# A change to a kernel

A Trainium2 kernel in Tile for eight cores. Each change is traced through the code before it is run; then its result is given, and at the end why.

## The reference

~~~python
import math
import jax, jax.numpy as jnp
from jax import lax
import numpy as np
D_MODEL = 1024
BATCH = 1
SEQ = 256
DEPTH = 2
HEAD_DIM = 64
N_HEADS = D_MODEL // HEAD_DIM
H_DSA = N_HEADS // 2
H_FOX = N_HEADS - H_DSA
D_LATENT = D_MODEL // 8
H_IDX = 8
D_IDX = 64
TOPK_MAX = 256
Q_BLOCK = 128
D_FF = ((8 * D_MODEL // 3 + 127) // 128) * 128
N_BUCKETS = 32
MAX_DISTANCE = 128
EPS = 1e-6
NEG = -1e30
kernel_name = 'hybrid_dsa_fox_macaron'
def rms_norm(x, g):
    xf = x.astype(jnp.float32)
    y = xf * lax.rsqrt(jnp.mean(xf * xf, axis=-1, keepdims=True) + EPS)
    return (y * g.astype(jnp.float32)).astype(x.dtype)
def swiglu(x, w_gate, w_up, w_down):
    return (jax.nn.silu(x @ w_gate) * (x @ w_up)) @ w_down
def t5_bucket(dist):
    n = jnp.maximum(dist, 0)
    max_exact = N_BUCKETS // 2
    nf = jnp.maximum(n, 1).astype(jnp.float32)
    large = max_exact + (jnp.log(nf / max_exact) / math.log(MAX_DISTANCE / max_exact)
                         * (N_BUCKETS - max_exact)).astype(jnp.int32)
    large = jnp.minimum(large, N_BUCKETS - 1)
    return jnp.where(n < max_exact, n, large)
def to_blocks(a):
    b, s = a.shape[:2]
    return jnp.moveaxis(a.reshape((b, s // Q_BLOCK, Q_BLOCK) + a.shape[2:]), 1, 0)
def from_blocks(a):
    nb, b, qb = a.shape[:3]
    return jnp.moveaxis(a, 0, 1).reshape((b, nb * qb) + a.shape[3:])
def dsa_attention(q, c_kv, q_idx, k_idx, w_idx, w_uk, w_uv, rel_bias):
    b, s = q.shape[:2]
    k_sel = min(TOPK_MAX, s // 4)
    q_lat = jnp.einsum('bshd,chd->bshc', q, w_uk)
    key_pos = jnp.arange(s)
    def block(args):
        blk, ql, qi, wi = args
        t = blk * Q_BLOCK + jnp.arange(Q_BLOCK)
        rel = jnp.einsum('bqhd,bsd->bqhs', qi, k_idx).astype(jnp.float32) * (D_IDX ** -0.5)
        score = jnp.einsum('bqh,bqhs->bqs', wi.astype(jnp.float32) * (H_IDX ** -0.5), jax.nn.relu(rel))
        score = jnp.where(key_pos[None, None, :] <= t[None, :, None], score, NEG)
        _, idx = lax.top_k(score, k_sel)
        c_sel = jax.vmap(lambda cb, ib: cb[ib])(c_kv, idx)
        dist = t[None, :, None] - idx
        bias = jnp.moveaxis(rel_bias[t5_bucket(dist)], -1, 2)
        logits = (jnp.einsum('bqhc,bqkc->bqhk', ql, c_sel).astype(jnp.float32) * (HEAD_DIM ** -0.5)
                  + bias.astype(jnp.float32))
        logits = jnp.where((dist >= 0)[:, :, None, :], logits, NEG)
        p = jax.nn.softmax(logits, axis=-1).astype(c_kv.dtype)
        return jnp.einsum('bqhk,bqkc->bqhc', p, c_sel)
    nb = s // Q_BLOCK
    o_lat = from_blocks(lax.map(block, (jnp.arange(nb), to_blocks(q_lat), to_blocks(q_idx), to_blocks(w_idx))))
    return jnp.einsum('bshc,chd->bshd', o_lat, w_uv)
def fox_attention(q, k, v, log_f):
    b, s = q.shape[:2]
    cum = jnp.cumsum(log_f, axis=1)
    cum_k = jnp.moveaxis(cum, 1, 2)
    key_pos = jnp.arange(s)
    def block(args):
        blk, qb, cq = args
        t = blk * Q_BLOCK + jnp.arange(Q_BLOCK)
        logits = (jnp.einsum('bqhd,bshd->bhqs', qb, k).astype(jnp.float32) * (HEAD_DIM ** -0.5)
                  + jnp.moveaxis(cq, 1, 2)[..., None] - cum_k[:, :, None, :])
        logits = jnp.where(key_pos[None, None, None, :] <= t[None, None, :, None], logits, NEG)
        p = jax.nn.softmax(logits, axis=-1).astype(v.dtype)
        return jnp.einsum('bhqs,bshd->bqhd', p, v)
    nb = s // Q_BLOCK
    return from_blocks(lax.map(block, (jnp.arange(nb), to_blocks(q), to_blocks(cum))))
def token_mixing(h, w_in, b_forget, g_ckv, w_uk, w_uv, w_out, rel_bias):
    b, s, _ = h.shape
    sizes = [H_DSA * HEAD_DIM, D_LATENT, H_IDX * D_IDX, D_IDX, H_IDX, 3 * H_FOX * HEAD_DIM, H_FOX]
    points = []
    acc = 0
    for sz in sizes[:-1]:
        acc += sz
        points.append(acc)
    proj = h @ w_in
    q_a, c_raw, q_i, k_i, w_i, qkv_f, f_logit = jnp.split(proj, points, axis=-1)
    q_a = q_a.reshape(b, s, H_DSA, HEAD_DIM)
    c_kv = rms_norm(c_raw, g_ckv)
    q_i = q_i.reshape(b, s, H_IDX, D_IDX)
    qkv_f = qkv_f.reshape(b, s, 3, H_FOX, HEAD_DIM)
    log_f = jax.nn.log_sigmoid(f_logit.astype(jnp.float32) + b_forget.astype(jnp.float32))
    o_a = dsa_attention(q_a, c_kv, q_i, k_i, w_i, w_uk, w_uv, rel_bias)
    o_f = fox_attention(qkv_f[:, :, 0], qkv_f[:, :, 1], qkv_f[:, :, 2], log_f)
    o = jnp.concatenate([o_a.reshape(b, s, H_DSA * HEAD_DIM), o_f.reshape(b, s, H_FOX * HEAD_DIM)], axis=-1)
    return o @ w_out
def setup_float32(seed: int = 0) -> dict:
    key = jax.random.key(0)
    ks = jax.random.split(key, 20)
    in_width = H_DSA * HEAD_DIM + D_LATENT + H_IDX * D_IDX + D_IDX + H_IDX + 3 * H_FOX * HEAD_DIM + H_FOX
    f32 = jnp.float32
    def nrm(k, shape, fan_in):
        return jax.random.normal(k, shape, f32) * (fan_in ** -0.5)
    def gain(k, shape):
        return 1.0 + 0.05 * jax.random.normal(k, shape, f32)
    return {
        'x': jax.random.normal(ks[0], (BATCH, SEQ, D_MODEL), f32),
        'ffn1_norm': gain(ks[1], (DEPTH, D_MODEL)),
        'ffn1_gate': nrm(ks[2], (DEPTH, D_MODEL, D_FF), D_MODEL),
        'ffn1_up': nrm(ks[3], (DEPTH, D_MODEL, D_FF), D_MODEL),
        'ffn1_down': nrm(ks[4], (DEPTH, D_FF, D_MODEL), D_FF),
        'mix_norm': gain(ks[5], (DEPTH, D_MODEL)),
        'w_in': nrm(ks[6], (DEPTH, D_MODEL, in_width), D_MODEL),
        'b_forget': 2.0 + 3.0 * jax.random.uniform(ks[7], (DEPTH, H_FOX), f32),
        'ckv_norm': gain(ks[8], (DEPTH, D_LATENT)),
        'w_uk': nrm(ks[9], (DEPTH, D_LATENT, H_DSA, HEAD_DIM), D_LATENT),
        'w_uv': nrm(ks[10], (DEPTH, D_LATENT, H_DSA, HEAD_DIM), D_LATENT),
        'w_out': nrm(ks[11], (DEPTH, D_MODEL, D_MODEL), D_MODEL),
        'ffn2_norm': gain(ks[12], (DEPTH, D_MODEL)),
        'ffn2_gate': nrm(ks[13], (DEPTH, D_MODEL, D_FF), D_MODEL),
        'ffn2_up': nrm(ks[14], (DEPTH, D_MODEL, D_FF), D_MODEL),
        'ffn2_down': nrm(ks[15], (DEPTH, D_FF, D_MODEL), D_FF),
        'rel_bias': 0.5 * jax.random.normal(ks[16], (N_BUCKETS, H_DSA), f32),
        'final_norm': gain(ks[17], (D_MODEL,)),
    }
def reference_float32(x, ffn1_norm, ffn1_gate, ffn1_up, ffn1_down, mix_norm, w_in, b_forget, ckv_norm,
              w_uk, w_uv, w_out, ffn2_norm, ffn2_gate, ffn2_up, ffn2_down, rel_bias, final_norm):
    h = x
    for l in range(DEPTH):
        h = h + 0.5 * swiglu(rms_norm(h, ffn1_norm[l]), ffn1_gate[l], ffn1_up[l], ffn1_down[l])
        h = h + token_mixing(rms_norm(h, mix_norm[l]), w_in[l], b_forget[l], ckv_norm[l],
                             w_uk[l], w_uv[l], w_out[l], rel_bias)
        h = h + 0.5 * swiglu(rms_norm(h, ffn2_norm[l]), ffn2_gate[l], ffn2_up[l], ffn2_down[l])
    return rms_norm(h, final_norm)
_drawn_inputs = setup_float32
def setup_float32(seed=0):
    import zlib
    import numpy as np
    out = dict(_drawn_inputs(seed))
    spreads = {}
    factors = {}
    for name, (base, spread) in spreads.items():
        noise = np.random.default_rng([zlib.crc32(name.encode()), seed]).standard_normal(out[name].shape)
        drawn = base * np.exp(spread * noise) if base else spread * noise
        out[name] = __import__('jax').numpy.asarray(drawn.astype(out[name].dtype))
    for name, factor in factors.items():
        out[name] = (out[name] * factor).astype(out[name].dtype)
    return out
def setup_inputs():
    return {k: jnp.asarray(v).astype(jnp.bfloat16) for k, v in setup_float32(0).items()}
def reference(**inputs):
    out = reference_float32(**{k: v.astype(jnp.float32) for k, v in inputs.items()})
    return jax.tree.map(lambda v: v.astype(jnp.bfloat16), out)
~~~

## The kernel

This version passes the check below. Parts that the changes do not touch are left out, as marked.

~~~python
import itertools
import math
import ml_dtypes
import numpy as np
import concourse.bass as bass
from concourse import mybir
dt = mybir.dt
ALU = mybir.AluOpType
ACT = mybir.ActivationFunctionType
AX = mybir.AxisListType
BF, F32 = dt.bfloat16, dt.float32
NCORE = 8
D = 1024
S = 256
L = 2
FF = 2816
FC = FF // NCORE
KC = D // 128
# ... lines 19 to 22 left out
GROUPS = [list(range(NCORE))]
# ... lines 24 to 33 left out
def _bucket(dist):
    n = np.maximum(dist, 0)
    nf = np.maximum(n, 1).astype(np.float32)
    large = 16 + (np.log(nf / np.float32(16)) / np.float32(math.log(128 / 16)) * np.float32(16)).astype(np.int32)
    return np.where(n < 16, n, np.minimum(large, 31))
def _tables():
    bf = ml_dtypes.bfloat16
    c128 = np.zeros((128, 512), np.float32)
    c128[:, 0:128] = np.eye(128)
    c128[:, 128:256] = 1.0
    q, s = np.arange(128)[:, None], np.arange(128)[None, :]
    c128[:, 256:384] = np.where(s <= q, 0.0, NEG)
# ... lines 46 to 55 stand in the diff
    onehot[_bucket(255 - j)[past], j[past]] = 1.0
# ... lines 57 to 63 stand in the diff
    return (a if hasattr(a, "tensor") else a[:]).tensor.name
TICK = 8192 / 2400
class _Plan:
    def __init__(self):
        self.free = {"PE": 0.0, "DVE": 0.0, "ACT": 0.0}
        self.dma = [(0.0, 0.0)]
        self.columns = {}
        self.quiet = set()
        self.at = {}
        self.last = None
        self.now = 0.0
    def ready(self, deps):
        return max((self.at.get(_key(d), math.inf) for d in deps), default=0.0)
# ... lines 77 to 86 left out
    def op(self, engine, out, reads, cost, latency, inst):
        start = max([self.free[engine]] + [self.at.get(_key(r), 0.0) for r in reads])
# ... lines 89 to 96 left out
        self.at[key] = max(self.at.get(key, 0.0), end + latency) if engine == "PE" else end + latency
        self.now = max(self.now, end)
        self.last = (inst, end)
class _Engine:
    def __init__(self, plan, name, engine):
        self.plan, self.name, self.engine = plan, name, engine
# ... lines 103 to 130 left out
def kernel(tc, ins, outs):
    nc = tc.nc
    x, out = ins["x"], outs[0]
    plan = _Plan()
    pe, ve, ac = (_Engine(plan, k, e) for k, e in (("PE", nc.tensor), ("DVE", nc.vector), ("ACT", nc.scalar)))
    po, sy = nc.gpsimd, nc.sync
    t128, tf32, tone, tmask = _tables()
    c128_d = nc.inline_tensor(t128, name="c128")
# ... lines 139 to 147 left out
    ):
        def ctile(shape, dtype, name, pool=cp):
            return pool.tile(shape, dtype, name=name, tag=name)
        def wk(shape, dtype, name, bufs=2):
            return kp.tile(shape, dtype, name=name, tag=name, bufs=bufs)
        free_banks = [(0.0, i) for i in range(7)]
        in_use = {}
        def bank(shape, dtype=F32):
            t_free, i = min(free_banks)
            free_banks.remove((t_free, i))
            t = pp.tile(shape, dtype, name=f"bank{i}", tag=f"bank{i}", bufs=1)
            plan.at[_key(t)] = t_free
            plan.free["PE"] = max(plan.free["PE"], t_free)
            in_use[id(t)] = (i, t)
            return t
        def release(*tiles):
            for t in tiles:
                free_banks.append((max(plan.free["DVE"], plan.free["ACT"]) + 0.1, in_use.pop(id(t))[0]))
        c128 = ctile([128, 512], BF, "c128")
        ac.engine.dma_start(out=c128[:], in_=c128_d[:, :])
        ident, ones, maskf, selT = c128[:, 0:128], c128[:, 128:256], c128[:, 256:384], c128[0:16, 384:512]
        xt = [ctile([128, D], BF, f"xt{X}") for X in range(2)]
        for X in range(2):
            sy.dma_start(out=xt[X][:], in_=x[0, X * 128 : X * 128 + 128, :])
        zeros = ctile([128, 128], BF, "zeros")
        ve.engine.memset(zeros[:], 0.0)
        graw = ctile([56, 128], BF, "graw")
        for i, n in enumerate(("ffn1_norm", "mix_norm", "ffn2_norm")):
            ac.engine.dma_start(out=graw[i * 16 : i * 16 + 16, :], in_=ins[n].rearrange("l (c p) -> (l c) p", p=128))
# ... lines 177 to 185 stand in the diff
        po.memset(epsc[:], 128 * EPS)
        po.memset(relw[:], 0.0)
        po.memset(relw[32:33, 120:128], 1.0)
        ac.engine.dma_start(out=relw[0:32, 120:128], in_=ins["rel_bias"][:, :])
        posone = ctile([1, 128], F32, "posone")
        po.memset(posone[:], 1.0)
        one8 = ctile([8, 1], F32, "one8")
# ... lines 193 to 200 left out
        def load(ns, tile, out_, in_):
            with nc.allow_non_contiguous_dma(reason="columns of a weight"):
                chunks.append((ns / 1e3, sy.dma_start(out=out_, in_=in_), _key(tile), part[0]))
            pending[_key(tile)] = pending.get(_key(tile), 0) + 1
            plan.at[_key(tile)] = math.inf
        def load_ffn(l, which):
            part[0] = l, which
            G = ctile([128, KC * FC + 32], BF, f"G{l}{which}", wp)
            U = ctile([128, KC * FC + 32], BF, f"U{l}{which}", wp)
            Dn = ctile([128, 3, D], BF, f"D{l}{which}", wp)
            po.memset(G[:, KC * FC:], 0.0)
            po.memset(U[:, KC * FC:], 0.0)
            for k in range(0, KC, 4):
                for t, n in ((G, "gate"), (U, "up")):
                    load(
# ... lines 216 to 219 left out
            dsrc = ins[f"ffn{which}_down"][l]
            load(795, Dn, Dn[:, 0, :], dsrc[0:128])
            load(795, Dn, Dn[:, 1, :], dsrc[128:256])
            load(596, Dn, Dn[0:96, 2, :], dsrc[256:352])
            return G, U, Dn
        def load_mix(l):
            part[0] = l, "proj"
            W = {}
            w = ins["w_in"][l].rearrange("(c p) f -> p c f", p=128)
            for n, width in (("qi", 512), ("kw", 72), ("a", 128), ("c", 128), ("g", 192)):
                W[n] = ctile([128, KC, width], BF, f"W{n}{l}", wp)
            po.memset(W["c"][:, :, 0:64], 0.0)
            ukr = ctile([128, 128], BF, f"ukr{l}", wp)
            po.memset(ukr[:, 64:128], 0.0)
            load(91, ukr, ukr[:, 0:64], ins["w_uk"][l].rearrange("c h d -> c (h d)")[:, bass.ds(pid * 64, 64)])
            bfg = ctile([1, 1], BF, f"bf{l}", wp)
            load(10, bfg, bfg[:], ins["b_forget"][l : l + 1, bass.ds(pid, 1)])
            gc = ctile([128, 128], BF, f"gc{l}", wp)
            load(182, gc, gc[:], ins["ckv_norm"][l : l + 1, :].to_broadcast([128, 128]))
            load(820, W["kw"], W["kw"][:], w[:, :, 1152:1224])
            for k in range(0, KC, 2):
                load(795, W["qi"], W["qi"][:, k : k + 2, :], w[:, k : k + 2, 640:1152])
            load(728, W["a"], W["a"][:, :, 0:64], w[:, :, bass.ds(pid * 64, 64)])
            load(728, W["a"], W["a"][:, :, 64:128], w[:, :, bass.ds(1224 + pid * 64, 64)])
            load(448, W["c"], W["c"][:, :, 0:1], w[:, :, bass.ds(2760 + pid, 1)])
            load(728, W["c"], W["c"][:, :, 64:128], w[:, :, bass.ds(1736 + pid * 64, 64)])
            load(1456, W["g"], W["g"][:, :, 0:128], w[:, :, 512:640])
            load(728, W["g"], W["g"][:, :, 128:192], w[:, :, bass.ds(2248 + pid * 64, 64)])
            part[0] = l, "out"
# ... lines 249 to 261 stand in the diff
            W["gc"] = ctile([128, 128], F32, f"gcf{l}", wp)
            W["raw"] = ukr, bfg, gc
            return W
        def prepare(W):
            ukr, bfg, gc = W["raw"]
            yield "PE", (ukr,), 4
            pt = bank([128, 128], BF)
            pe.transpose(pt[:], ukr[:], ident)
            yield "DVE", (pt, bfg, gc), 4
            ve.tensor_copy(W["uk"][0:64, :], pt[0:64, :])
            release(pt)
            po.tensor_copy(W["bf"][:], bfg[:])
            po.tensor_scalar(W["nbf"][:], bfg[:], -1.0, None, ALU.mult)
            po.tensor_scalar(W["gc"][:], gc[:], math.sqrt(128.0), None, ALU.mult)
            for n in ("bf", "nbf", "gc"):
                plan.at[_key(W[n])] = plan.now + 1.0
        weights = {(0, 1): load_ffn(0, 1)}
        upfront = len(chunks)
        pid = sy.partition_id()
        xo = ctile([16, 2, D], BF, "xo")
# ... lines 282 to 288 stand in the diff
        weights[1, 1] = load_ffn(1, 1)
        weights[1, "mix"] = load_mix(1)
        weights[1, 2] = load_ffn(1, 2)
        queue = chunks[upfront:]
        def loaded(chunk, start):
# ... lines 294 to 296 left out
            if not pending[key]:
                plan.at[key] = end + 1.7
        for t, key in ((3.5, xt[0]), (3.1, c128), (4.3, xt[1]), (5.0, graw), (5.0, f32c), (5.5, relw), (1.0, zeros)):
            plan.at[_key(key)] = t
        for c in chunks[:upfront]:
            loaded(c, 3.5)
        for key in (xo, win, masks):
            plan.at[_key(key)] = 10.5
# ... lines 305 to 308 left out
        def pump(force=False):
            while queue and plan.last and (
                force or (not plan.quiet and plan.dma[-1][1] < plan.last[1] + LEAD and due[0] < plan.last[1])
            ):
                c = queue.pop(0)
                due.pop(0)
                tc.add_manual_dep(
                    c[1].ins, plan.last[0].ins.name,
                    mybir.DependencyInfo(mybir.DependencyClass.Sync, mybir.DependencyReason.DATA), reason="paced load",
                )
                loaded(c, plan.last[1] + 1.25)
                force = False
        shared = []
        def rbuf(shape, name):
            t = ctile(shape, BF, name, rp)
# ... lines 324 to 333 stand in the diff
                inc = cc.remote_dma_broadcast_einops(dst, src, remote_sem=sem, **how)
                cc.wait_inc(sem, inc, acquire=[dst])
                cost = (math.prod(src.shape[1:]) * 2 * src.shape[0]) * (8 if "repeat" in how else 1) / 358e3
                plan.at[token] = plan.transfer(plan.ready([src]) + 0.5, cost) + 0.35
            def gather(dst, src, token):
                exchange(dst, src, token, repeat="R p f -> S p R f")
# ... lines 340 to 343 left out
            def advance(thread):
                step = next(thread, None)
                if step is not None:
                    threads.append((step, next(count), thread))
            spawn = advance
            def expected(entry):
# ... lines 350 to 354 left out
                if X is not None:
# ... lines 356 to 371 left out
            def keep_warm(gap):
                end = plan.free["PE"] + gap - 0.15
                w = None
                while plan.free["PE"] + 512 * plan.column(plan.free["PE"]) < end:
                    k = plan.tick(plan.free["PE"])
                    if plan.columns.get(k, 0) > 3500:
                        plan.free["PE"] = (k + 1) * TICK - 8.5
                    else:
# ... lines 380 to 386 stand in the diff
                else:
                    done = 4
                yield "ACT", (h,), 0
                ac.activation(sq[:, done:], h[:, done:], ACT.Square)
                yield "PE", (sq,), 0
                st = bank([128, 16])
# ... lines 393 to 430 stand in the diff
                    row = lambda c: hv[:, :, c, :]
                else:
                    row, deps = (lambda c: first[:, c, :]), (first,)
                act = wk([128, 3, 128], BF, "act")
                gu = [None] * 3
                def project(j, i, c):
                    w = (G, U)[i]
                    o = c * FC + j * 128
                    return pe.matmul(
                        gu[j][:, i, :], w[:, o : o + 128], row(c),
                        start=(i == 0 and c == 0), stop=(c == KC - 1), skip_group_check=True,
                    )
                if first is not None and X == 0:
                    yield "PE", deps, 2
                    gu = [bank([128, 2, 128]) for _ in range(3)]
                    for c in range(KC):
                        for j in range(3):
                            project(j, 0, c)
# ... lines 449 to 455 stand in the diff
                        for i in range(2):
                            yield "PE", deps + (G, U), 2
                            if i == 0:
# ... lines 459 to 465 stand in the diff
                    for b in range(2):
                        yield "PE", ((_key(act), k), Dn), 1
                        if k == 1:
                            plan.quiet.add((X, "rs"))
                        if k == 0:
                            pd[b] = bank([128, 4, 128])
                        for i in range(4):
                            c = b * 4 + i
                            pe.matmul(
                                pd[b][:, i, :], Dn[0:n, k, c * 128 : c * 128 + 128], act[0:n, k, :],
                                start=(k == 0 and i == 0), stop=(k == 2), skip_group_check=True,
                            )
                for b in range(2):
                    yield "ACT", (pd[b],), 0
                    dn = wk([128, 8, 4, 16], BF, "dn", 3)
                    for i, eng in ((0, ac.copy), (2, ve.tensor_copy)):
                        eng(dn[:].rearrange("p s c t -> p c s t")[:, i : i + 2], pd[b][:, i : i + 2, :].rearrange("p c (s t) -> p c s t", s=8))
                    release(pd[b])
                    scatter(RS[X][b][:], dn[:].rearrange("p s c t -> p s (c t)"), ("rs", X, b))
                plan.quiet.discard((X, "rs"))
                hn = wk([128, KC, 16], F32, "h", 4)
                sq = wk([128, KC, 16], BF, "sq")
                for b in range(2):
                    yield "PE", (("rs", X, b), h), 0
                    plan.quiet.add((X, "ag"))
                    ps = bank([128, 64])
                    for r in range(8):
                        pe.matmul(ps[:], ident, RS[X][b][:, r, :], start=(r == 0), stop=(r == 7))
                    yield "DVE", (ps,), 0
                    part = slice(4 * b, 4 * b + 4)
                    ve.scalar_tensor_tensor(
                        hn[:, part].rearrange("p c t -> p (c t)"), ps[:], 0.5, h[:, part].rearrange("p c t -> p (c t)"), ALU.mult, ALU.add
                    )
# ... lines 499 to 505 stand in the diff
                ve.tensor_reduce(nm[:], pl[:, 0:n], AX.X, ALU.max, negate=True)
                yield "ACT", (nm,), 1
                p = wk([128, 256], BF, name + "p")
                sm = wk([128, 1], F32, name + "sm")
                ac.activation(p[:, 0:n], pl[:, 0:n], ACT.Exp, bias=nm[:], accum_out=sm[:])
                release(pl)
                yield "DVE", (sm,), 1
                rs = wk([128, 1], F32, name + "rs")
                ve.reciprocal(rs[:], sm[:])
# ... lines 515 to 518 left out
                pt = bank([128, 256], BF)
                for k in range(n // 128):
                    pe.transpose(pt[:, k * 128 : k * 128 + 128], pn[:, k * 128 : k * 128 + 128], ident)
                yield "ACT" if copy == ac.copy else "DVE", (pt,), 1
                copy(out_[:, 0:n], pt[:, 0:n])
                release(pt)
            def mix(h, hn, W, kv, X, l, gain, then):
                n = 128 * (X + 1)
# ... lines 527 to 534 stand in the diff
                    pe.matmul(pw8[:], W["kw"][:, c, 64:72], hn[:, c, :], start=(c == 0), stop=(c == KC - 1))
                yield "DVE", (pw8,), 1
                z = wk([8, 128], F32, "z")
                ve.tensor_tensor(
                    z[:].rearrange("p (a t j) -> p a t j", a=2, t=16), headsel.rearrange("p (a t j) -> p a t j", a=2, t=16),
                    pw8[:].unsqueeze(1).unsqueeze(3).to_broadcast([8, 2, 16, 4]), ALU.mult,
                )
                release(pw8)
                yield "PE", (hn, W["qi"]), 1
                pq4 = bank([128, 16, 4])
                for j in range(4):
                    for c in range(KC):
                        pe.matmul(pq4[:, :, j], W["qi"][:, c, 128 * j : 128 * j + 128], hn[:, c, :], start=(j == 0 and c == 0), stop=(c == KC - 1), skip_group_check=True)
                yield "ACT", (pq4,), 1
                qi = wk([128, 64], BF, "qi")
                ac.copy(qi[:], pq4[:].rearrange("p t j -> p (t j)"))
                release(pq4)
                yield "PE", (z,), 1
                pw = bank([128, 1])
# ... lines 554 to 556 left out
                ac.copy(wcol[:], pw[:])
                release(pw)
                yield "PE", (ag,), 1
                pk = bank([72, 128])
# ... lines 561 to 566 stand in the diff
                release(pk)
                yield "PE", (kv["ki"], qi), 0
                prel = bank([128, 256])
                for a in range(2):
                    hp = slice(64 * a, 64 * a + 64)
                    pe.matmul(prel[hp, 0:n], qi[hp, :], kv["ki"][hp, 0:n], start=True, stop=True)
                yield "DVE", (prel, wcol), 0
                rw = wk([128, 256], F32, "rw")
                ve.tensor_scalar(rw[:, 0:n], prel[:, 0:n], 0.0, wcol[:], ALU.max, ALU.mult)
# ... lines 576 to 582 stand in the diff
                m8 = wk([16, 8], F32, "m8")
                for r in range(TOPK // 8):
                    src = work if r else psc
                    yield "DVE", (src,), 2
                    ve.max(m8[:], src[:, 0:n])
                    yield "DVE", (m8,), 2
# ... lines 589 to 602 stand in the diff
                yield "PE", (pt,), 0
                pol = bank([128, 128])
                for k in range(X + 1):
                    pe.matmul(pol[:], kv["c"][:, k, :], pt[:, k * 128 : k * 128 + 128], start=(k == 0), stop=(k == X))
                yield "ACT", (pol,), 0
                ol = wk([128, 128], BF, "ol")
# ... lines 609 to 637 stand in the diff
                tv = lambda a: a.rearrange("p (s t) -> p s t", s=8)
                O = OB[l][X]
                yield "PE", (W["a"],), 2
                pa = bank([128, 128])
                for c in range(KC):
# ... lines 643 to 646 left out
                release(pa)
                spawn(gate(hv, W, kv, X, l))
                spawn(latent(hv, W, kv, X, l))
                yield "PE", (qa, W["uk"]), 1
                pl = bank([128, 128])
# ... lines 652 to 654 left out
                ac.copy(QS[:], tv(pl[:]))
                release(pl)
                scatter(QL[l][X][:], QS[:], ("ql", l, X))
                yield "PE", (qa, ("fk", l, X), ("cum", l, X)), 1
                pf = bank([128, 256])
                pe.matmul(pf[:, 0:n], qa[64:128, :], kv["fk"][64:128, 0:n], start=True, stop=False)
                pe.matmul(pf[:, 0:n], posone[:], kv["cum"][0:1, 0:n], start=False, stop=False)
                pe.matmul(pf[:, n - 128 : n], ident, maskf, start=False, stop=True)
                pt = wk([128, 256], BF, "fpt")
                yield from softmax_t(pf, n, "f", ac.copy, pt)
                yield "PE", (pt, ("v", l, X)), 1
                pvf = bank([128, 128])
# ... lines 667 to 673 left out
            def gate(hv, W, kv, X, l):
# ... lines 675 to 698 left out
                plan.at["cum", l, X] = plan.at[_key(kv["cum"])]
            def latent(hv, W, kv, X, l):
                cols = slice(X * 128, X * 128 + 128)
                yield "DVE", (("ag", X),), 1
                hc = wk([128, KC, 128], BF, "hc")
                ve.tensor_copy(hc[:].rearrange("p c (r t) -> p c r t", r=8), hv.rearrange("p r c t -> p c r t"))
                yield "PE", (hc, W["g"]), 2
                pgc = bank([128, 192])
                for c in range(KC):
                    pe.matmul(pgc[:], hc[:, c, :], W["g"][:, c, :], start=(c == 0), stop=(c == KC - 1))
# ... lines 709 to 713 left out
                ac.activation(lc[:], ss[:], ACT.Ln, bias=epsc[:])
                ac.activation(rc[:], lc[:], ACT.Exp, scale=-0.5)
                ac.copy(kv["v"][:, X, :], pgc[:, 128:192])
                plan.at["v", l, X] = plan.at[_key(kv["v"])]
                yield "DVE", (rc, W["gc"]), 1
                ve.scalar_tensor_tensor(kv["c"][:, X, :], pgc[:, 0:128], rc[:], W["gc"][:], ALU.mult, ALU.mult)
                release(pgc)
                yield "PE", (kv["c"],), 1
                pct = bank([128, 128], BF)
                pe.transpose(pct[:], kv["c"][:, X, :], ident)
                yield "ACT", (pct,), 2
                ac.copy(kv["ct"][:, cols], pct[:])
                release(pct)
                plan.at["ct", l, X] = plan.at[_key(kv["ct"])]
                yield "ACT", (("ql", l, X),), 2
# ... lines 729 to 747 stand in the diff
                pe.transpose(pg_[:], graw[:], ident[0:56, 0:56])
                yield "DVE", (pg_,), 0
                ve.tensor_scalar(gains[:].rearrange("p n c -> p (n c)"), pg_[:], 32.0, None, ALU.mult)
                release(pg_)
            def start(X):
                yield "PE", (xt[X], c128), 0
                px = bank([128, KC, 128], BF)
                for c in range(KC):
                    pe.transpose(px[:, c, :], xt[X][:, c * 128 : c * 128 + 128], ident)
                sq = wk([128, KC, 128], BF, "hc")
                for c in range(0, KC, 4):
                    yield "ACT", (px,), 0
                    ac.activation(sq[:, c : c + 4], px[:, c : c + 4], ACT.Square)
                yield "PE", (sq,), 0
                st = bank([128, 128])
                for c in range(KC):
                    pe.matmul(st[:], ones, sq[:, c, :], start=(c == 0), stop=(c == KC - 1))
                yield "ACT", (st,), 0
                lg = wk([128, 128], F32, "lgx")
                ac.activation(lg[:], st[:], ACT.Ln, bias=epsd[:])
                release(st)
# ... lines 769 to 775 stand in the diff
                if X == 0:
                    plan.at[_key(hx)] -= 1.4
                h = wk([128, KC, 16], F32, "h", 4)
                stage(0, 0, X, h, None, hx)
                yield "PE", (xo,), 3
                pt = bank([128, KC, 16], BF)
                for c in range(KC):
                    pe.transpose(pt[:, c, :], xo[:, X, c * 128 : c * 128 + 128], ident[0:16, 0:16])
                yield "DVE", (pt,), 3
                ve.tensor_copy(h[:], pt[:])
# ... lines 786 to 794 stand in the diff
                        kvs[l] = {
                            "ki": wk([128, 256], BF, "ki", 1), "fk": wk([128, 256], BF, "fk", 1), "ct": wk([128, 256], BF, "ct", 1),
                            "c": wk([128, 2, 128], BF, "ckv", 1), "v": wk([128, 2, 64], BF, "v", 1), "cum": wk([1, 256], F32, "cum", 1),
                        }
# ... lines 799 to 805 stand in the diff
                for q in range(16):
                    if q:
                        yield "PE", (win,), 3
                    pe.matmul(pb[:], relw[:, (15 - q) * 8 : (15 - q) * 8 + 128], win[:, 15 - q : 271 - q], start=(q == 0), stop=(q == 15))
                yield "DVE", (pb,), 3
# ... lines 811 to 817 stand in the diff
                spawn(start(0))
                spawn(start(1))
                spawn(position_bias())
                spawn(prepare(weights[0, "mix"]))
                spawn(prepare(weights[1, "mix"]))
                run()
~~~

## The check

Each version is built for the chip and then run in the instruction-level simulator with its race detector on. The run must end, and the outputs must be finite and agree with the reference within bounds. A version can fail by a data race, a semaphore race, a deadlock, NaN or inf, wrong values, a read of memory that it has not written, or a refusal by the build. The simulator fills memory that was never written with NaN and refuses most reads of bytes that still belong to an earlier tile. Tile gives a tile its slot at its first write; tiles of one tag take their slots in the order in which the code first writes them, while other ready work may be reordered; a deadlock over slots is found when the kernel is built. The race detector takes semaphore waits and drains, with what follows from them, as order. Queue order serves between TensorE's matmuls and transposes, except in the row-tile case below; on another engine it does not order a compute instruction's write after an earlier compute instruction's read, whatever the distance. It also counts as data races, when nothing orders them, two engines on one PSUM bank and 32-partition quadrant, reads included; two matmuls from different row tiles of one tiling mode into one bank and quadrant; and two Pool instructions in which different Q7 cores both read or both write the same 16 partitions, the cores being counted from each operand's start partition. A wait on an engine's compute instruction covers its earlier compute instructions. Most reads of SBUF or PSUM bytes last written under another tensor's name are refused, padding included.

## Change 1, to the kernel above

~~~diff
--- before.py
+++ after.py
@@ -46,10 +46,9 @@
     c128[0:16, 384:512] = np.repeat(np.eye(16), 8, axis=1)
     row = np.arange(128)
     par, qr, pair = row // 64, row % 64 // 4, row % 4
-    f32 = np.zeros((128, 160), np.float32)
+    f32 = np.zeros((128, 144), np.float32)
     f32[row, qr] = 1.0
     f32[2 * pair + par, 16 + row] = 1.0
-    f32[0:16, 144:160] = np.eye(16)
     j = np.arange(384)
     onehot = np.zeros((33, 384), np.float32)
     past = j <= 255
@@ -57,7 +56,7 @@
     onehot[32, ~past] = NEG
     t = 128 + 16 * np.arange(8)[:, None, None] + np.arange(16)[None, :, None]
     masks = np.where(np.arange(256)[None, None, :] <= t, 0.0, NEG).astype(np.float32)
-    return c128.astype(bf), f32, onehot.astype(bf), masks
+    return c128.astype(bf), f32, onehot.astype(bf), masks.astype(bf)
 def _key(a):
     if isinstance(a, (str, tuple)):
         return a
@@ -177,9 +176,9 @@
         ac.engine.dma_start(out=graw[48:56, :], in_=ins["final_norm"].rearrange("(c p) -> c p", p=128))
         gains = ctile([128, 7, KC], F32, "gains")
         ac.engine.preload_act_table_set("natural_log_exp_and_others")
-        f32c = ctile([128, 160], F32, "f32c")
+        f32c = ctile([128, 144], F32, "f32c")
         ac.engine.dma_start(out=f32c[:], in_=f32_d[:, :])
-        sel, headsel, id16 = f32c[:, 0:16], f32c[0:8, 16:144], f32c[0:16, 144:160]
+        sel, headsel = f32c[:, 0:16], f32c[0:8, 16:144]
         relw = ctile([33, 31 * 8], BF, "relw")
         epsd, epsc = ctile([128, 1], F32, "epsd"), ctile([128, 1], F32, "epsc")
         po.memset(epsd[:], D * EPS)
@@ -249,13 +248,8 @@
             W["uv"] = ctile([128, 512], BF, f"uv{l}", wp)
             load(364, W["uv"], W["uv"][:], ins["w_uv"][l].rearrange("c h d -> c (h d)"))
             W["wo"] = wo = ctile([128, 8, D], BF, f"wo{l}", wp)
-            for i in range(2):
-                for k in range(0, 8, 2):
-                    load(
-                        795, wo,
-                        wo[64 * i : 64 * i + 64, k : k + 2],
-                        ins["w_out"][l][512 * i + 64 * k : 512 * i + 64 * k + 128].rearrange("(h d) f -> d h f", h=2),
-                    )
+            for k in range(0, 8, 2):
+                load(1589, wo, wo[:, k : k + 2], ins["w_out"][l].rearrange("(c p) f -> p c f", p=128)[:, k : k + 2])
             W["uk"] = ctile([128, 128], BF, f"uk{l}", wp)
             W["bf"] = ctile([1, 1], F32, f"bff{l}", wp)
             W["nbf"] = ctile([1, 1], F32, f"nbf{l}", wp)
@@ -282,7 +276,7 @@
         sy.dma_start(out=xo[:], in_=x[0].rearrange("(two p) d -> p two d", two=2)[bass.ds(pid * 16, 16)])
         win = ctile([33, 272], BF, "win")
         sy.dma_start(out=win[:], in_=one_d[:, bass.ds(112 - pid * 16, 272)])
-        masks = ctile([16, 256], F32, "masks")
+        masks = ctile([16, 256], BF, "masks")
         sy.dma_start(out=masks[:], in_=mask_d[bass.ds(pid, 1), :, :].squeeze(0))
         weights[0, "mix"] = load_mix(0)
         weights[0, 2] = load_ffn(0, 2)
@@ -324,10 +318,11 @@
             shared.append(t[:])
             return t
         AG = [rbuf([128, 8, 128], f"ag{X}") for X in range(2)]
+        RB = [rbuf([128, 8, 32], f"rb{X}") for X in range(2)]
         RS = [[rbuf([128, 8, 64], f"rs{X}{b}") for b in range(2)] for X in range(2)]
         QL = [[rbuf([128, 8, 16], f"ql{l}{X}") for X in range(2)] for l in range(L)]
         OB = [[rbuf([128, 8, 16], f"or{l}{X}") for X in range(2)] for l in range(L)]
-        with tc.collective(replica_groups=GROUPS, shared_outs=shared, sems=2 * (9 * L)) as cc:
+        with tc.collective(replica_groups=GROUPS, shared_outs=shared, sems=2 * (9 * L + 3)) as cc:
             free = list(cc.sems)
             def exchange(dst, src, token, **how):
                 sem = free.pop()
@@ -380,7 +375,7 @@
                         if w is None:
                             w = pp.tile([128, 4, 128], F32, name="fill", tag="fill", bufs=1)
                         pe.matmul(w[:], zeros[:], zeros[:].unsqueeze(1).to_broadcast([128, 4, 128]), start=True, stop=True)
-            def norm_gather(h, gain, X, then, sq=None):
+            def norm_gather(h, gain, X, then, sq=None, how="normed"):
                 if sq is None:
                     sq = wk([128, KC, 16], BF, "sq")
                     done = 0
@@ -393,38 +388,78 @@
                 for c in range(KC):
                     pe.matmul(st[:], ones, sq[:, c, :], start=(c == 0), stop=(c == KC - 1))
                 yield "DVE", (h,), 0
-                hg = wk([128, KC, 16], F32, "hg")
+                hg = wk([128, KC, 16], BF if how == "apart" else F32, "hg" + how)
                 ve.tensor_tensor(hg[:], h[:], gains[:, gain].unsqueeze(2).to_broadcast([128, KC, 16]), ALU.mult)
+                if how == "apart":
+                    gather(AG[X][:], hg[:].rearrange("p c t -> p (c t)"), ("ag", X))
+                    plan.quiet.discard((X, "ag"))
+                    hn = None
+                    then(h, hn)
                 yield "ACT", (st,), 0
                 lg = wk([128, 16], F32, "lg")
                 ac.activation(lg[:], st[:], ACT.Ln, bias=epsd[:])
                 release(st)
                 rstd = wk([128, 16], F32, "rstd")
                 ac.activation(rstd[:], lg[:], ACT.Exp, scale=-0.5)
+                if how == "apart":
+                    gather(RB[X][:], rstd[:].bitcast(BF), ("rb", X))
+                    return
                 yield "DVE", (hg, rstd), 0
-                hn = wk([128, KC, 16], BF, "hn", 4)
-                ve.tensor_tensor(hn[:], hg[:], rstd[:].unsqueeze(1).to_broadcast([128, KC, 16]), ALU.mult)
+                if how == "last":
+                    hn = wk([128, 16, KC], BF, "hnl")
+                    hn_out = hn[:].rearrange("p t c -> p c t")
+                else:
+                    hn = wk([128, KC, 16], BF, "hn", 4)
+                    hn_out = hn[:]
+                ve.tensor_tensor(hn_out, hg[:], rstd[:].unsqueeze(1).to_broadcast([128, KC, 16]), ALU.mult)
+                if how == "last":
+                    yield "PE", (hn,), 0
+                    py = bank([128, 128], BF)
+                    pe.transpose(py[:], hn[:].rearrange("p t c -> p (t c)"), ident)
+                    yield "ACT", (py,), 0
+                    hn = wk([128, 128], BF, "yt")
+                    ac.copy(hn[:], py[:])
+                    release(py)
+                    gather(AG[X][:], hn[:], ("ag", X))
+                    sy.dma_start(
+                        out=out[0, X * 128 : X * 128 + 128, :].flatten().rearrange("(r p d) -> p r d", r=8, p=128), in_=AG[X][:]
+                    )
+                    return
                 gather(AG[X][:], hn[:].rearrange("p c t -> p (c t)"), ("ag", X))
                 plan.quiet.discard((X, "ag"))
                 then(h, hn)
             def view(X):
                 return AG[X][:].rearrange("p r (c t) -> p r c t", c=KC)
-            def silu(gu, act, j, X):
-                yield "ACT", (gu,), 1
+            def silu(gu, act, j, X, apart):
                 n = 128 if j < 2 else 96
+                g, u = gu[0:n, 0, :], gu[0:n, 1, :]
+                if apart:
+                    norms = RB[X][0:n].rearrange("p r t -> p (r t)").bitcast(F32)
+                    yield "DVE", (gu, ("rb", X)), 1
+                    gs = wk([128, 128], F32, "gs", 3)
+                    us = wk([128, 128], F32, "us", 3)
+                    ve.tensor_tensor(gs[0:n], g, norms, ALU.mult)
+                    g = gs[0:n]
+                yield "ACT", (gs if apart else gu,), 1
                 e = wk([128, 128], F32, "e", 4)
-                ac.activation(e[0:n], gu[0:n, 0, :], ACT.Exp, scale=-1.0)
+                ac.activation(e[0:n], g, ACT.Exp, scale=-1.0)
+                if apart:
+                    yield "DVE", (gu,), 1
+                    ve.tensor_tensor(us[0:n], u, norms, ALU.mult)
+                    release(gu)
+                    u = us[0:n]
                 yield "ACT", (e,), 1
                 ac.activation(e[0:n], e[0:n], ACT.Ln, bias=1.0)
                 yield "ACT", (e,), 1
                 ac.activation(e[0:n], e[0:n], ACT.Exp, scale=-1.0)
                 yield "DVE", (e,), 1
-                ve.tensor_tensor(e[0:n], e[0:n], gu[0:n, 0, :], ALU.mult)
+                ve.tensor_tensor(e[0:n], e[0:n], g, ALU.mult)
                 yield "DVE", (e,), 1
-                ve.tensor_tensor(act[0:n, j, :], e[0:n], gu[0:n, 1, :], ALU.mult)
+                ve.tensor_tensor(act[0:n, j, :], e[0:n], u, ALU.mult)
                 plan.at[_key(act), j] = plan.at[_key(act)]
-                release(gu)
-            def ffn(h, X, W, gain, then, first=None):
+                if not apart:
+                    release(gu)
+            def ffn(h, X, W, gain, then, how, first=None):
                 G, U, Dn = W
                 if first is None:
                     hv, deps = view(X), (("ag", X),)
@@ -449,7 +484,7 @@
                             project(j, 1, c)
                     for j in range(3):
                         plan.at[_key(gu[j])] = max(plan.at[_key(gu[j])], plan.at[_key(U)] - 1.4)
-                        spawn(silu(gu[j], act, j, X))
+                        spawn(silu(gu[j], act, j, X, first is None))
                     plan.free["PE"] = max(plan.free["PE"], plan.at[_key(U)] - 1.4)
                 else:
                     for j in range(3):
@@ -459,7 +494,7 @@
                                 gu[j] = bank([128, 2, 128])
                             for c in range(KC):
                                 project(j, i, c)
-                        spawn(silu(gu[j], act, j, X))
+                        spawn(silu(gu[j], act, j, X, first is None))
                 pd = [None] * 2
                 for k in range(3):
                     n = 128 if k < 2 else 96
@@ -499,7 +534,7 @@
                     release(ps)
                     if b == 0:
                         ac.activation(sq[:, 0:4], hn[:, 0:4], ACT.Square)
-                yield from norm_gather(hn, gain, X, then, sq)
+                yield from norm_gather(hn, gain, X, then, sq, how)
             def softmax_t(pl, n, name, copy, out_):
                 yield "DVE", (pl,), 1
                 nm = wk([128, 1], F32, name + "nm")
@@ -527,8 +562,6 @@
                 cols = slice(X * 128, X * 128 + 128)
                 hv = view(X)
                 ag = ("ag", X)
-                tv = lambda a: a.rearrange("p (s t) -> p s t", s=8)
-                O = OB[l][X]
                 yield "PE", (hn, W["kw"]), 1
                 pw8 = bank([8, 16])
                 for c in range(KC):
@@ -561,6 +594,8 @@
                 for c in range(KC):
                     pe.matmul(pk[:], W["kw"][:, c, :], hv[:, :, c, :], start=(c == 0), stop=(c == KC - 1))
                 spawn(own_head(hv, W, kv, X, l))
+                spawn(logits(kv, X, l))
+                spawn(fox_out(W, X, l))
                 yield "ACT", (pk,), 0
                 ac.copy(kv["ki"][64:128, cols], pk[0:64, :])
                 ac.copy(kv["ki"][0:64, cols], pk[0:64, :])
@@ -576,7 +611,7 @@
                 release(prel)
                 yield "PE", (rw,), 0
                 psc = bank([16, 256])
-                pe.matmul(psc[:, 0:n], id16, masks[:, 256 - n : 256], start=True, stop=False)
+                pe.matmul(psc[:, 0:n], ident[0:16, 0:16], masks[:, 256 - n : 256], start=True, stop=False)
                 pe.matmul(psc[:, 0:n], sel, rw[:, 0:n], start=False, stop=True)
                 yield "DVE", (psc,) if X == 0 else (psc, ("mask", l, 0)), 0
                 work = wk([16, 256], F32, "work")
@@ -589,14 +624,14 @@
                     ve.match_replace(work[:, 0:n], m8[:], src[:, 0:n], TAKEN)
                     if not r:
                         release(psc)
+                    if r == 6:
+                        plan.at["late", l, X] = plan.at[_key(work)]
                 yield "DVE", (work,), 0
                 mb = wk([16, 256], BF, "mb")
                 ve.tensor_scalar(mb[:, 0:n], work[:, 0:n], -2e38, NEG, ALU.is_gt, ALU.mult)
                 plan.at["mask", l, X] = plan.at[_key(mb)]
-                yield "PE", (mb, ("qv", l, X), ("ct", l, X), bias), 0
-                pq = bank([128, 256])
-                pe.matmul(pq[:, 0:n], qvs[l, X][:], kv["ct"][:, 0:n], start=True, stop=False)
-                pe.matmul(pq[:, 0:n], ident, bias[:, 256 - n : 256], start=False, stop=False)
+                yield "PE", (mb, ("logits", l, X)), 0
+                pq = plogits[l, X]
                 pe.matmul(pq[:, 0:n], selT, mb[:, 0:n], start=False, stop=True)
                 pt = wk([128, 256], BF, "dpt")
                 yield from softmax_t(pq, n, "d", ac.copy, pt)
@@ -609,29 +644,51 @@
                 ac.copy(ol[:], pol[:])
                 release(pol)
                 yield "PE", (ol, W["uv"]), 0
-                po_ = bank([64, 8, 16])
+                po_ = bank([128, 4, 16])
                 olv = ol[:].rearrange("c (t h) -> c h t", h=8)
                 for hh in range(8):
-                    pe.matmul(po_[:, hh, :], W["uv"][:, hh * 64 : hh * 64 + 64], olv[:, hh, :], start=True, stop=True)
+                    o = 64 * (hh % 2)
+                    pe.matmul(po_[o : o + 64, hh // 2, :], W["uv"][:, hh * 64 : hh * 64 + 64], olv[:, hh, :], start=True, stop=True)
                 yield "ACT", (po_,), 0
-                ac.copy(O[0:64], po_[:])
+                O = wk([128, 4, 16], BF, "O")
+                ac.copy(O[:], po_[:])
                 release(po_)
-                yield "PE", (O, ("fox", l, X), W["wo"]), 1
-                pw_ = bank([128, KC, 16])
-                for hh in range(8):
-                    if hh == 4:
-                        yield "PE", (), 1
-                        plan.quiet.add((X, "ag"))
+                yield "PE", (O, ("out", l, X)), 1
+                plan.quiet.add((X, "ag"))
+                pw_ = pouts[l, X]
+                for hh in range(4):
                     for c in range(KC):
                         pe.matmul(
                             pw_[:, c, :], W["wo"][:, hh, c * 128 : c * 128 + 128], O[:, hh, :],
-                            start=(hh == 0 and c == 0), stop=(hh == 7), skip_group_check=True,
+                            start=False, stop=(hh == 3), skip_group_check=True,
                         )
                 yield "DVE", (pw_,), 0
                 out_ = wk([128, KC, 16], F32, "h", 4)
                 ve.tensor_tensor(out_[:], pw_[:], h[:], ALU.add)
                 release(pw_)
-                yield from norm_gather(out_, gain, X, then)
+                yield from norm_gather(out_, gain, X, then, how="apart")
+            def fox_out(W, X, l):
+                yield "ACT", (("fox", l, X),), 1
+                F = wk([128, 4, 16], BF, "F")
+                arrived = OB[l][X][64:128].rearrange("p (k two) t -> p k two t", two=2)
+                for i in range(2):
+                    ac.copy(F[64 * i : 64 * i + 64], arrived[:, :, i, :])
+                yield "PE", (F, W["wo"], ("mask", l, X)), 2
+                pw_ = pouts[l, X] = bank([128, KC, 16])
+                for hh in range(4):
+                    for c in range(KC):
+                        pe.matmul(
+                            pw_[:, c, :], W["wo"][:, 4 + hh, c * 128 : c * 128 + 128], F[:, hh, :],
+                            start=(hh == 0 and c == 0), stop=False, skip_group_check=True,
+                        )
+                plan.at["out", l, X] = 0.0
+            def logits(kv, X, l):
+                n = 128 * (X + 1)
+                yield "PE", (("qv", l, X), ("ct", l, X), bias, ("late", l, X)), 1
+                pq = plogits[l, X] = bank([128, 256])
+                pe.matmul(pq[:, 0:n], qvs[l, X][:], kv["ct"][:, 0:n], start=True, stop=False)
+                pe.matmul(pq[:, 0:n], ident, bias[:, 256 - n : 256], start=False, stop=False)
+                plan.at["logits", l, X] = 0.0
             def own_head(hv, W, kv, X, l):
                 n = 128 * (X + 1)
                 cols = slice(X * 128, X * 128 + 128)
@@ -729,19 +786,6 @@
                 qv = qvs[l, X] = wk([128, 128], BF, "qv")
                 ac.copy(qv[:].rearrange("p (t r) -> p r t", r=8), QL[l][X][:])
                 plan.at["qv", l, X] = plan.at[_key(qv)]
-            def finish(X):
-                yield "DVE", (("ag", X),), 0
-                fc = wk([128, KC, 128], BF, "hc")
-                ve.tensor_copy(fc[:].rearrange("p c (r t) -> p c r t", r=8), view(X).rearrange("p r c t -> p c r t"))
-                yield "PE", (fc,), 0
-                py = bank([128, D], BF)
-                for c in range(KC):
-                    pe.transpose(py[:, c * 128 : c * 128 + 128], fc[:, c, :], ident)
-                yield "DVE", (py,), 0
-                yt = wk([128, D], BF, "yt", 1)
-                ve.tensor_copy(yt[:], py[:])
-                release(py)
-                sy.dma_start(out=out[0, X * 128 : X * 128 + 128, :], in_=yt[:])
             def first_gains():
                 yield "PE", (graw, c128), 0
                 pg_ = bank([128, 56], BF)
@@ -769,7 +813,7 @@
                 rstd = lg
                 ac.activation(rstd[:], lg[:], ACT.Exp, scale=-0.5)
                 yield "DVE", (rstd, gains), 0
-                hx = wk([128, KC, 128], BF, "hx")
+                hx = AG[X]
                 for c in range(KC):
                     ve.scalar_tensor_tensor(hx[:, c, :], px[:, c, :], gains[:, 0, c : c + 1], rstd[:], ALU.mult, ALU.mult)
                 release(px)
@@ -786,9 +830,6 @@
                 release(pt)
             def stage(l, k, X, h, hb, first=None):
                 progress[X] = 3 * l + k
-                if l == L:
-                    spawn(finish(X))
-                    return
                 then = lambda h, hb: stage(l + (k == 2), (k + 1) % 3, X, h, hb)
                 if k == 1:
                     if X == 0:
@@ -799,7 +840,8 @@
                     spawn(mix(h, hb, weights[l, "mix"], kvs[l], X, l, 4 + l, then))
                     return
                 gain = 2 + l if k == 0 else 1 if l < L - 1 else 6
-                spawn(ffn(h, X, weights[l, 1 if k == 0 else 2], gain, then, first))
+                how = "normed" if k == 0 else "apart" if l < L - 1 else "last"
+                spawn(ffn(h, X, weights[l, 1 if k == 0 else 2], gain, then, how, first))
             def position_bias():
                 yield "PE", (win, relw), 3
                 pb = bank([128, 256])
@@ -811,7 +853,7 @@
                 ve.tensor_copy(bias[:], pb[:])
                 release(pb)
             bias = ctile([128, 256], BF, "bias")
-            kvs, qvs = {}, {}
+            kvs, qvs, plogits, pouts = {}, {}, {}, {}
             with tc.manual_schedule():
                 plan.free["PE"] = 1.0
                 spawn(first_gains())
~~~

### Trace

1. Hunks in order.
- `_tables`: f32 table narrows to 144 columns, the fp32 identity goes, masks become bf16. `f32c`, `sel`, `headsel` follow.
- `load_mix`: `wo` is loaded as `(c p) f -> p c f`, 4 loads instead of 8.
- `masks` tile becomes BF.
- New shared `RB[X]` [128,8,32] BF; sems 2*(9L+3).
- `norm_gather`: modes "normed", "apart", "last"; tags `hg`+how, `hnl`, `yt`.
- `silu`: scales by `norms` when apart; tags `gs`, `us`, 3 buffers each. `ffn` passes the flag and `how`.
- `mix`: `logits` and `fox_out` become threads; `po_` is [128,4,16]; `O` and `F` are work tiles; `pw_` and `pq` come from dictionaries.
- `finish` removed; `hx = AG[X]`; `stage` selects `how`.

2. Masks and identity. `mask_d` comes from `masks.astype(bf)` and lands in a BF tile, so the sync-queue DMA casts nothing; the Trainium skill ties casts to GpSimd. The first psc matmul is `ident[0:16, 0:16]` by `masks`, both bf16; the next, `sel` by `rw`, is fp32 in both. PSUM accumulates fp32 either way. A mask of 0 is exact, and NEG only has to stay huge and above the `-2e38` threshold. f32c columns used end at 144, the new width. Closed.

3. Head layout of `wo`. `wo[p, c]` is now row 128c+p. For c=0..3 that is DSA head 2c+p//64; for c=4..7 it is the fox head. `po_[o:o+64, hh//2]` with `o = 64*(hh%2)` puts head 5 at partitions 64..127, slot 2, matching row 128*2+64. `F[64*i : 64*i+64]` takes `arrived[:, :, i, :]`, head 2k+i, the same layout. The old code multiplied partitions 64..127 of O by the second half of `w_out`, so fox data arrives there; the scatter line itself is left out.

4. `po_` flags. Eight matmuls, each start=True and stop=True, M=64, K=128, at column positions 0 and 64. Does the clear at hh=2 damage hh=0? The skill's PSUM page says only bits are cleared, not data, and nothing accumulates later. Column tiles differ in quadrant and the row tile is the whole array. All 128 partitions are written before `ac.copy(O[:], po_[:])`. Closed.

5. `pw_` across two threads. `fox_out` issues hh=0,c=0 with start=True, clearing the bank's bits in all four quadrants. c=1..7 find clear bits and overwrite; hh=1..3 add. `mix` then adds hh=0..3 with start=False. Could `mix` run first? It yields on `("out", l, X)`, and `ready` gives infinity until `fox_out` sets it after its last matmul. Another tile cannot take the bank: `in_use` keeps it until `release(pw_)`. `pq` works likewise: start=True in `logits`, token, then `selT` with stop=True; `softmax_t` releases it.

6. Can a new token fail to appear? `"late"` is set at r==6. The reference selects min(256, 64)=64, so with TOPK=64 r runs 0..7 and reaches 6. `logits` waits for qv, ct, bias and late; none depends on logits. `fox_out` waits for mask, set before `mix` needs `pw_`. No planner cycle. Banks live longer, but `pq` is taken late in the top-k rounds and `pw_` after the mask, so pressure stays moderate; the scheduling lines that could count banks are left out.

7. Semaphores. Per X and layer the old count is ag 3, rs 4, ql 1, fox 1 = 9. RB is sent after mix 0, after ffn (0,2), and after mix 1: 3 per X. 2*(9*2+3)=42 matches, and each exchange pops its own.

8. Mode pairing. ffn (0,0) has `first` set, so its silu is not apart. (0,2) follows a mix, apart. (1,0) follows (0,2), which has k=2 and l<L-1, apart. (1,2) follows mix 1, apart. (1,2) ends "last". The mixes follow k=0, "normed", so they get a real `hn`; `hn = None` reaches only ffn, which does not use it.

9. RB contents. `rstd` is [128,16] F32; its bitcast is [128,32] BF, gathered to [128, 8, 32]. Read back as F32, `(r t)` gives column 16r+t, the token order of `row(c) = hv[:, :, c, :]`. `ones` makes the sum equal in every partition, so `RB[X][0:n]` is right for every feature row. The scale commutes with gate and up projections; `silu` applies it to g and u. The DVE ops read one PSUM input and one SBUF input, and later pairs start at partition 0. Closed.

10. May a remote RB write overtake a local read? The next RB write comes from a core that has received rs for both halves from every core. Each scatter follows down matmuls over k=0..2, which need every `act`, which needs both `gs` and `us`, hence every `norms` read. For mix 1 the intervening ffn (1,0) supplies the same chain. Ordered.

11. `hx = AG[X]`. VectorE writes all c=0..7, [128,8,128], under AG's own name, then PE reads it. The first remote write to AG[X] follows rs from this core, which follows every projection. For the early AG send after a mix: the sender needs fox from all cores, and a core's fox depends on its gate and latent results, so `hc` and the forget projection are done. `pk` is issued on PE before own_head's `pa`; the TensorE page says matmuls complete in program order, so a wait on that later matmul covers it.

12. "last". `hnl` is [128,16,8], fully written through a strided view. The transpose gives row 8t+c, column p; bf16, unit step, even length. After gather `AG[q, r, d]` goes to flat r*16384 + q*128 + d, that is token 16r+t, feature 128c+d. Correct. The output DMA follows `cc.wait_inc(..., acquire=[dst])`, so its source is ordered. Missing `quiet.discard` only stops pacing of loads, and all weights are needed before this point.

13. Slots. Could a fourth `gs` be put on VectorE ahead of the first `gs`'s last read, also on VectorE? One tile group is 16 matmuls of 128 columns, about 0.9 µs, so a fourth group normally arrives after the first chain has progressed; but when rb is late, three start together and X=1 could press in. `e` has four buffers under the same pattern. The planner's order is not fully printed, so a small possibility remains. `us` takes its slot only at its own write.

14. Space: RB 1 KiB, gs and us 3 KiB, small tiles about 3 KiB; `hx` and the old `yt` give back more than 4 KiB. Growth is small.

15. Weighing. No certain fault appears. The riskiest new access is the local write of `hx` into the remotely written AG[X], closed by the rs exchange that precedes every gather. What remains is the `gs`/`us` slot order and bank pressure under the planner, both only possible. The forecast is a pass.

Verdict before the run: it passes the check (chance of passing: 77 in 100).

### Result

The version produced NaN or inf.

~~~text
concourse.bass_interp.WorkerFailure: Worker process crashed during simulation: 6 (exit code 1)
Worker 6 raised bass_rust.NonfiniteError: rstd_1205 has 128 nan elements, 3.125%
~~~

## Trying a fix

Worker 6 found 128 NaN elements, 3.125%, in the tile `rstd_1205`. That percentage makes 4096 elements, while `rstd` is [128, 16] F32, or 2048. The 4096 are the BF elements of `gather(RB[X][:], rstd[:].bitcast(BF), ("rb", X))`, the line that sets the fault off. Half of them are low fp32 halves, whose arbitrary mantissa bits can set all eight bf16 exponent bits: NaN. `ones` gives every partition the same sum, so one token's bad half is repeated 128 times, exactly the count. The fp32 norms are finite. A repair can carry them under their own dtype at source, destination and reader: `rbuf` then needs a dtype and both bitcasts go. Rounding them to BF would also do, but loses precision. No other printed send uses a bitcast.

~~~diff
--- before.py
+++ after.py
@@ -314,10 +314,10 @@
                 force = False
         shared = []
-        def rbuf(shape, name):
-            t = ctile(shape, BF, name, rp)
+        def rbuf(shape, name, dtype=BF):
+            t = ctile(shape, dtype, name, rp)
             shared.append(t[:])
             return t
         AG = [rbuf([128, 8, 128], f"ag{X}") for X in range(2)]
-        RB = [rbuf([128, 8, 32], f"rb{X}") for X in range(2)]
+        RB = [rbuf([128, 8, 16], f"rb{X}", F32) for X in range(2)]
         RS = [[rbuf([128, 8, 64], f"rs{X}{b}") for b in range(2)] for X in range(2)]
         QL = [[rbuf([128, 8, 16], f"ql{l}{X}") for X in range(2)] for l in range(L)]
@@ -403,5 +403,5 @@
                 ac.activation(rstd[:], lg[:], ACT.Exp, scale=-0.5)
                 if how == "apart":
-                    gather(RB[X][:], rstd[:].bitcast(BF), ("rb", X))
+                    gather(RB[X][:], rstd[:], ("rb", X))
                     return
                 yield "DVE", (hg, rstd), 0
@@ -435,5 +435,5 @@
                 g, u = gu[0:n, 0, :], gu[0:n, 1, :]
                 if apart:
-                    norms = RB[X][0:n].rearrange("p r t -> p (r t)").bitcast(F32)
+                    norms = RB[X][0:n].rearrange("p r t -> p (r t)")
                     yield "DVE", (gu, ("rb", X)), 1
                     gs = wk([128, 128], F32, "gs", 3)
~~~

The send now reads 2048 finite fp32 values, and the receiver reads them in the same (r t) order. Bytes, slots and semaphore counts stay: RB is still 512 bytes per partition per half. The planner's cost counts two bytes an element, so it places the rb token slightly early, which can move the order of work. The risks are a remote send that dislikes F32, and a race that the NaN hid; both look smaller than the fault removed. Chance of passing: 85 in 100.

The patched version passed the check.

The run confirms that the non-finite reading is gone and that no race hid behind it, in the simulator only, since the patched version was not run on a chip. The same bytes travel, so the patch quiets the check and gives up nothing of the change. The four edits were not tested apart. The planner's `* 2` now counts half the bytes of this send, and the cost expression is the place to mend that. "all eight bf16 exponent bits: NaN" is inf where the low seven bits are zero.

## Why change 1 failed

The rule that decides the case comes from the message: the source of a send such as this gather is tested for finite values as the dtype of its access pattern, not as that of the tile behind it. Before the change the sends of `hn` and `dn` read numbers that had been written as BF, and `rstd` was read only as F32, by the multiply that makes `hn`.

If the low mantissa bits are evenly spread, a value's low half reads as non-finite with chance 1 in 256. Over 16 tokens, 2 halves, 3 sends and 8 cores, 768 values give about 3 hits.

On a chip the copy moves bits and `norms` restores the fp32, so only the checker objects.

The trace in hindsight. Step 9 went wrong. It noted "its bitcast is [128,32] BF", followed the bytes until they were "Read back as F32", confirmed the column order and wrote "Closed." It assumed that a view which restores the bits at the far end is invisible in between. It never asked what the 32 bf16 numbers are.

The check requires finite outputs and lists "NaN or inf" among the failures; the message shows that the test also covers a tile on the way. Counting the values sent at 1 in 256 each gives about a 95% chance of at least one non-finite reading.

Step 15 named the local write of `hx` into `AG[X]` as the riskiest access. That line also stands in the patched version, as do the `gs` and `us` tags doubted in step 13. The patched version passed with both unchanged.

To carry over. When a change sends fp32 data through a bf16 bitcast under a checker that tests for non-finite values, ask what the low halves read as, and count the values sent against the 1 in 256 chance each. A count and its percentage in the message give the number of elements tested, and, where the view covers the whole tile once, with the tile's shape the element size of the view.
